# A change to a kernel

A Trainium2 kernel in Tile. Each change is traced through the code before it is run; then its result is given, and at the end why.

## The inputs

From the reference program:

~~~python
D_MODEL = 1024
BATCH = 1
SEQ = 256
DEPTH = 2
PLE_DIM = 256
DIFF_HEADS = 8
DIFF_HEAD_DIM = 64
DIFF_V_DIM = 2 * DIFF_HEAD_DIM
MLA_HEADS = 8
MLA_Q_RANK = 384
MLA_KV_RANK = 256
MLA_NOPE_DIM = 64
MLA_ROPE_DIM = 32
MLA_V_DIM = 64
ROPE_THETA = 10000.0
REL_BUCKETS = 32
REL_MAX_DIST = 128
DENSE_FF = 2816
N_EXPERTS = 8
TOP_K = 2
EXPERT_FF = 3584
EXPERT_BLOCK = 128
Q_BLOCK = 128
EPS = 1e-5
DEEPNORM_ALPHA = (2.0 * DEPTH) ** 0.25
DEEPNORM_BETA = (8.0 * DEPTH) ** -0.25
N_DENSE = (DEPTH + 1) // 2
N_MOE = DEPTH // 2
DIFF_Q_COLS = DIFF_HEADS * 2 * DIFF_HEAD_DIM
DIFF_K_COLS = DIFF_HEADS * 2 * DIFF_HEAD_DIM
DIFF_V_COLS = DIFF_HEADS * DIFF_V_DIM
GATE_COLS = 2 * D_MODEL
IN_SIZES = (DIFF_Q_COLS, DIFF_K_COLS, DIFF_V_COLS, MLA_Q_RANK, MLA_KV_RANK, MLA_ROPE_DIM, GATE_COLS)
IN_SPLIT_IDX = [sum(IN_SIZES[:j + 1]) for j in range(len(IN_SIZES) - 1)]
IN_COLS = sum(IN_SIZES)
D_FF = 2816
A_CHUNK = 128
A_GROUPS = 4
A_GROUP_DIM = 128
B_WINDOW = 128
C_HEADS = 4
def setup_inputs(seed=0):
    out = dict(first_inputs(seed))
    for name, value in second_inputs(seed + 1).items():
        if name != "x":
            out[name + "_2"] = value
    return out
def setup_inputs(seed=0):
    import zlib
    import numpy as np
    out = dict(_drawn_inputs(seed))
    spreads = {}
    factors = {'mla_kv_norm_g': 3.198, 'attn_sinks_2': 3.117, 'b_gate': 4.577}
    for name, (base, spread) in spreads.items():
        noise = np.random.default_rng([zlib.crc32(name.encode()), seed]).standard_normal(out[name].shape)
        drawn = base * np.exp(spread * noise) if base else spread * noise
        out[name] = __import__('jax').numpy.asarray(drawn.astype(out[name].dtype))
    for name, factor in factors.items():
        out[name] = (out[name] * factor).astype(out[name].dtype)
    return out
~~~

## The kernel

This version passes the check below. Parts that the changes do not touch are left out, as marked.

~~~python
import math
from contextlib import ExitStack, contextmanager
import numpy as np
import concourse.bacc as bacc
import concourse.bass as bass
import concourse.tile as tile
from concourse import mybir
from concourse.bass_utils import run_bass_kernel_spmd
F32 = mybir.dt.float32
F32R = mybir.dt.float32r
BF16 = mybir.dt.bfloat16
I32 = mybir.dt.int32
# ... lines 13 to 15 left out
P = 128
D = 1024
# ... lines 18 to 20 left out
SPLIT_BUFS = 6
LEAD = 2
# ... lines 23 to 33 stand in the diff
SB_EVERY = (2, 3)
SC_EVERY = 4
# ... lines 36 to 41 left out
LEAD_END = 5
LEAD_START = 5
# ... lines 44 to 50 stand in the diff
def host_constants():
    c = {}
# ... lines 53 to 64 left out
    half = 16
# ... lines 66 to 70 left out
    kk = np.arange(2 * P)
# ... lines 72 to 79 left out
    for off in (0, P):
        rows = []
# ... lines 82 to 98 left out
GAIN_AT = {}
# ... lines 100 to 110 left out
def small_operands(h):
# ... lines 112 to 119 left out
    by_key = pos.reshape(2, 4, 32).transpose(1, 0, 2).reshape(4, 64)
    si = np.concatenate([np.repeat(by_key, 32, 0), np.broadcast_to(pos, (P, 256)), pos.reshape(2, P).T], 1)
# ... lines 122 to 129 stand in the diff
        for ci, (a, b) in enumerate(chunks(n)):
            add((key, ci), name, idx, a, b)
    for i in range(2):
        for ci in range(6):
            add((i, "qkv", ci), "w_in", (i,), ci * 512, ci * 512 + 512)
        for ci in range(2):
# ... lines 136 to 138 left out
        full((i, "ukv"), "w_ukv", (i,), D)
        add((i, "ga", 1), "w_in", (i,), 4256, 4768)
        add((i, "gb", 0), "w_in", (i,), 4768, 5280)
        full((i, "bd"), "w_branch_diff", (i,), D)
        add((i, "gb", 1), "w_in", (i,), 5280, 5792)
        full((i, "bm"), "w_branch_mla", (i,), D)
        full((i, "wo"), "w_out", (i,), D)
        for ci in range(2):
            add((i, "pp", ci), "w_ple_proj", (i,), ci * 512, ci * 512 + 512)
        for ci in range(2):
            add((i, "pg", ci), "w_ple_gate", (i,), ci * 512, ci * 512 + 512)
        if i == 0:
            for ci, (a, b) in enumerate(chunks(2816)):
                add(("f1", ci), "dense_w1", (0,), a, b)
                add(("f3", ci), "dense_w3", (0,), a, b)
            full("f2", "dense_w2", (0,), D)
# ... lines 155 to 163 stand in the diff
            for ci, (a, b) in enumerate(chunks(2816)):
                add((l, tag, "a", ci), wi, (l,), a, b)
                add((l, tag, "b", ci), wi, (l,), 2816 + a, 2816 + b)
            full((l, tag, "o"), wo, (l,), D)
        ffn("F1", "ffn1_w_in_2", "ffn1_w_out_2")
        for key, a, b in (("au", 0, 512), ("av", 512, 1024), ("bq", 1024, 1536), ("bkv", 1536, 1792),
                          ("cq", 1792, 2304), ("ck", 2304, 2816), ("cv0", 2816, 3328), ("cv1", 3328, 3840),
                          ("cg0", 3840, 4352), ("cg1", 4352, 4864)):
            add((l, key), "w_in_2", (l,), a, b)
        for bi, br in enumerate(("a", "b", "c")):
# ... lines 174 to 176 left out
            full((l, "br" + br), "w_branch_%s_2" % br, (l,), D)
        full((l, "WO"), "w_out_2", (l,), D)
        ffn("F2", "ffn2_w_in_2", "ffn2_w_out_2")
    return out
def part_rows(n):
    return 2 if n > 256 else 4
# ... lines 183 to 189 stand in the diff
        g = []
        for k in range(0, kc, step):
            lk = min(step, kc - k)
# ... lines 193 to 209 stand in the diff
        self.loads = []
        self.splits = []
        self.index = {}
        self.next_load = 0
# ... lines 214 to 275 stand in the diff
            self.load()
# ... lines 277 to 294 stand in the diff
            hv = h[:, :sk * n].rearrange("p (k n) -> p k n", k=sk)
            lv = l[:, :sk * n].rearrange("p (k n) -> p k n", k=sk)
            i1 = nc.scalar.copy(hv, src)
            i2 = nc.vector.tensor_tensor(out=lv, in0=src, in1=hv.bitcast(F32), op=OP.subtract)
            if j == 0:
                m.tc.keep_in_program_order(i1)
            if self.pin:
                self.pin = False
                m.tc.keep_in_program_order(i2)
            self.ready[j] = (hv, lv)
            if last:
# ... lines 306 to 313 stand in the diff
        self.later = []
    def defer(self, fn, after=2):
        self.later.append([after, fn])
    def tick(self):
        for e in self.later:
            e[0] -= 1
        while self.later and self.later[0][0] <= 0:
            self.later.pop(0)[1]()
    def flush(self):
        while self.later:
            self.later.pop(0)[1]()
    def gemm(self, key, xT, hurry=False):
        m = self.m
        nc = m.nc
        ps = m.pmm.tile([P, 512], F32, name="mm", tag="mm")
        units = m.stream.index[key]
        for s in units:
            if hurry and s == units[-min(HURRY_AT, len(units))]:
                yield HURRY
            yield s
            li, kk, sk, k0, n, kc, last = m.stream.splits[s]
            wh, wl = m.stream.ready[s]
            for j in range(sk):
                k = k0 + j
# ... lines 338 to 341 left out
                nc.tensor.matmul(o, xl, wh[:, j, :], start=False, stop=(k == kc - 1))
            self.tick()
# ... lines 344 to 354 stand in the diff
                    m.nc.tensor.matmul(ps[c * 64:c * 64 + 64, :n], xT(k), w[:, c, j, :], start=(k == 0),
                                       stop=(k == kc - 1))
            m.stream.free(li)
            self.tick()
        return ps
def tview(groups):
    return lambda k: (groups[k // 4][:, 0, k % 4, :], groups[k // 4][:, 1, k % 4, :])
class Model:
    def __init__(self, tc, I, out, stop=None):
        self.tc = tc
        self.nc = tc.nc
        self.I = I
# ... lines 367 to 371 left out
    def after(self, *engines):
        with ExitStack() as cx:
            last = {}
# ... lines 375 to 391 left out
    def side(self, gen, every):
# ... lines 393 to 395 left out
    def side_tick(self):
        if not self.sides:
            return
        h = self.sides[0]
        h[2] += 1
        if h[2] >= h[1]:
            h[2] = 0
            self.side_step()
# ... lines 404 to 410 left out
    def drain(self, h):
        while h[0] is not None:
            self.side_step()
    def run_pair(self, g0, g1):
        S = self.stream
        def nxt(g):
# ... lines 417 to 420 left out
        cur = [nxt(g0), (BRK, 2)]
        gens = [g0, g1]
# ... lines 423 to 425 left out
        def step(i):
# ... lines 427 to 438 left out
        while cur[0] != DONE or cur[1] != DONE:
            d = pos[0] - pos[1]
            if cur[0] == HURRY:
                step(0)
            elif cur[1] == HURRY:
                step(1)
            elif isinstance(cur[1], tuple) and (d >= cur[1][1] or cur[0] == DONE or (cur[0] == BRK and d > 0)):
                step(1)
            elif isinstance(cur[0], int) and d < (cur[1][1] if isinstance(cur[1], tuple) else lead[0]):
                step(0)
            elif isinstance(cur[1], int) and d > 0:
                step(1)
            elif cur[0] == BRK and isinstance(cur[1], tuple):
                step(0)
            else:
                raise AssertionError((cur, pos))
# ... lines 455 to 463 stand in the diff
        return self.pst.tile(shape, dtype, name=name, tag="st")
    def kvt(self, shape, dtype=F32, name="kv"):
        return self.pkv.tile(shape, dtype, name=name, tag="kv")
    def sm(self, n, dtype=F32, name="sm"):
        return self.psm.tile([P, n], dtype, name=name, tag="sm")
    def aux(self, shape=(P, 512), name="aux"):
        return self.paux.tile(list(shape), F32, name=name, tag="aux")
    def bcast(self, row, n=D, name="bc"):
        t = self.A([P, n], F32, name=name) if n > 512 else self.st([P, n], F32, name=name)
        self.nc.gpsimd.dma_start(t, row.partition_broadcast(P))
        return t
# ... lines 475 to 482 left out
        for c1, c0 in ((-0.703952253, 0.703952253 * 2.38924456), (-0.50000012, 1.50000036)):
# ... lines 484 to 494 left out
    def meansq(self, st, n=1):
# ... lines 496 to 502 left out
    def T(self, src, k0, nk, gain=None, scale=None, dst=None):
        nc = self.nc
        tp = self.aux((P, 4, P), name="tp")
# ... lines 506 to 527 left out
    def Tplain(self, src, cols, width, dst, on_act):
        nc = self.nc
        tp = self.aux((P, 4, P), name="tp")
# ... lines 531 to 533 left out
        if on_act:
            nc.scalar.copy(dst, tp[:width, :n, :])
        else:
            nc.vector.tensor_copy(dst, tp[:width, :n, :])
    def staged(self, stages, n):
        for s in range(n + len(stages) - 1):
            for d in reversed(range(len(stages))):
                g = s - d
                if 0 <= g < n and stages[d] is not None:
                    stages[d](g)
            yield
    def plan(self):
# ... lines 546 to 568 stand in the diff
        self.c1 = c1
        self.ident = c1[:, :P]
# ... lines 571 to 574 left out
        nc.sync.dma_start(c1[:, :P], I["c1"][:, :P])
        self.X = []
        for t in range(2):
            x = self.A([P, D], F32, name="x0")
            for c in range(2 - t):
                w = D // (2 - t)
                nc.sync.dma_start(x[:, c * w:(c + 1) * w], I["x"][0, t * P:(t + 1) * P, c * w:(c + 1) * w])
# ... lines 582 to 592 left out
    def setup_side(self):
        nc, I = self.nc, self.I
        c1 = self.c1
# ... lines 596 to 603 left out
        for _ in range(SETUP_WAIT):
# ... lines 605 to 621 left out
        for i in range(2):
            r0, _ = GAIN_AT["diff_subln_g"]
# ... lines 624 to 634 left out
        for i in range(2):
            li = 0.8 - 0.6 * math.exp(-0.3 * i)
# ... lines 637 to 711 left out
        for kb, half in jobs:
# ... lines 713 to 732 left out
    def softmax_rows(self, s_ps, bias, rows, mx, sums, keys, init=None):
        nc = self.nc
        for ps, b, sb, c in rows:
# ... lines 736 to 739 left out
        nm = self.sm(n, name="nm")
        nc.vector.tensor_scalar(out=nm, in0=mx[:, :n], scalar1=-1.0, scalar2=None, op0=OP.mult)
        for ps, b, sb, c in rows:
            nc.scalar.activation(sb, sb, AF.Exp, bias=nm[:, c:c + 1], scale=1.0, accum_out=sums[:, c:c + 1])
        return nm
    def diff_attention(self, t, i, qT, kTs, vs, o):
        nc = self.nc
        nk = t + 1
        G = 4 // nk
        n = 8 // G
        keys = nk * P
        st = [{} for _ in range(n)]
# ... lines 752 to 761 left out
        def soft(g):
# ... lines 763 to 766 left out
            rows = [(d["s"][m][:, hh, :], self.bias[t](g * G + hh), d["a"][m][:, hh, :], m * G + hh)
# ... lines 768 to 786 left out
                    nc.tensor.transpose(d["tp"][:, hh * nk + kb, :], d["a"][0][:, hh, kb * P:(kb + 1) * P], self.ident)
# ... lines 788 to 819 left out
    def plain_attention(self, t, score_mm, bias, v_of, oT, nh, banks, init=None, sink=None):
        nc = self.nc
        nk = t + 1
        per = 4 // nk
        G = per * banks
        n = nh // G
        keys = nk * P
        st = [{} for _ in range(n)]
# ... lines 828 to 834 left out
        def soft(g):
# ... lines 836 to 839 left out
            rows = []
# ... lines 841 to 843 left out
            nm = self.softmax_rows(None, None, rows, mx, d["sum"], keys,
# ... lines 845 to 868 left out
                        nc.tensor.transpose(d["tp"][b][:, j * nk + kb, :], d["a"][b][:, j, kb * P:(kb + 1) * P],
                                            self.ident)
# ... lines 871 to 887 left out
        def out(g):
            d = st[g]
            n = per // 2
            for b in range(banks):
                k0 = (b * (nh // banks) + g * per) // 2
# ... lines 893 to 896 left out
    def layernorm(self, z, st, g, b, stats=None):
# ... lines 898 to 918 left out
    def ln_T(self, th, x, piece, gain=None):
        xg = [self.A([P, 2, 4, P], F32R, name="tg"), None]
        with self.tc.high_priority(offset=EV_PRIO):
# ... lines 922 to 931 left out
        if key not in self.sh:
# ... lines 933 to 949 left out
    def thread1(self, t):
        nc, I = self.nc, self.I
        th = Thread(self)
# ... lines 953 to 959 left out
        for i in range(2):
# ... lines 961 to 978 left out
            if t == 0 and i == 0:
                self.drain(self.t5)
# ... lines 981 to 1040 left out
            def toa(c):
                self.drain(da)
# ... lines 1043 to 1066 left out
            def tob():
                self.drain(ma[0])
# ... lines 1069 to 1152 left out
    def ffn_up(self, th, ka, kb, xT, rstd, n=2816):
        nc = self.nc
        hg = []
        for ci, c0 in enumerate(range(0, n, 512)):
# ... lines 1157 to 1174 left out
        ps = self.aux(name="lgp")
# ... lines 1176 to 1195 left out
    def routing(self):
        nc = self.nc
        lg = self.lg
        rank = self.pc.tile([P, 2, 8], F32, name="rank")
# ... lines 1200 to 1216 left out
        ps = self.aux(name="posp")
# ... lines 1218 to 1235 left out
        self.eid = self.pc.tile([P, 8], I32, name="eid")
        nc.vector.tensor_copy(self.eid, er)
# ... lines 1238 to 1246 stand in the diff
        nc.vector.tensor_scalar(out=g[:, 0:2], in0=ex, scalar1=1.0, scalar2=None, op0=OP.add)
        nc.vector.reciprocal(g[:, 0:2], g[:, 0:2])
# ... lines 1249 to 1264 left out
        nc.vector.tensor_scalar(out=cr[:, :BIG], in0=cr[:, :BIG], scalar1=-64.0, scalar2=None, op0=OP.add)
        cm = self.sm(1, name="cm")
        nc.vector.tensor_reduce(out=cm, in_=cr, axis=AX.X, op=OP.max)
# ... lines 1268 to 1274 stand in the diff
                                         op1=OP.mult)
    def gather(self, r):
        nc = self.nc
        s = self.kvt([P, 2, P], name="oh")
        self.onehot(s, self.iota, lambda t: self.rtab[:, 0, t, r:r + 1], lambda t: self.rtab[:, 1, t, r:r + 1])
        yield
        tp = self.aux((P, 4, P), name="ohp")
        for t in range(2):
# ... lines 1283 to 1289 stand in the diff
                for j in range(4):
                    k = c * 4 + j
                    for t in range(2):
                        nc.tensor.matmul(p[:, j, :], self.XM[t][:, k * P:(k + 1) * P], s[:, t, :], start=(t == 0),
                                         stop=(t == 1))
                gp.append(p)
                yield
                if c == 0:
                    nc.scalar.copy(sT, tp[:, 0:2, :])
            for p in gp:
                d = self.A([P, 2, 4, P], F32R, name="xe")
                nc.scalar.copy(d[:, 0], p)
                nc.vector.tensor_tensor(out=d[:, 1], in0=p, in1=d[:, 0].bitcast(F32), op=OP.subtract)
                xg.append(d)
        else:
            yield
            nc.scalar.copy(sT, tp[:, 0:2, :])
            tf = self.token_of_slot(tp)
            ti = self.sm(1, I32, name="toki")
            nc.vector.tensor_copy(ti, tf)
            rows = self.A([P, D], F32, name="rows")
            nc.gpsimd.indirect_dma_start(out=rows, out_offset=None, in_=self.xrows[:, :],
                                         in_offset=bass.IndirectOffsetOnAxis(ap=ti[:, 0:1], axis=0))
            for _ in range(GATHER_WAIT):
                yield
            for c in range(2):
                xg.append(self.A([P, 2, 4, P], F32R, name="xe"))
                self.T(rows, 4 * c, 4, dst=xg[c])
                yield
        self.EX[r] = (xg, sT)
    def token_of_slot(self, tp):
        nc = self.nc
        w = self.st([P, 2, P], name="tokw")
        for t in range(2):
            nc.vector.scalar_tensor_tensor(out=w[:, t, :], in0=self.iota, scalar=float(t * P), in1=tp[:, t, :],
                                           op0=OP.add, op1=OP.mult)
        tf = self.sm(1, name="tokf")
        nc.vector.tensor_reduce(out=tf, in_=w.rearrange("p t n -> p (t n)"), axis=AX.X, op=OP.add)
        return tf
    def gather64(self, r):
        nc = self.nc
        s = self.kvt([P, 2, 2, 64], name="oh")
        io = self.iota[:, None, :64].to_broadcast([P, 2, 64])
        self.onehot(s, io, lambda t: self.rtab[:, 0, t, r:r + 1], lambda t: self.rtab[:, 1, t, r:r + 1])
        yield
        tp = self.aux((P, 4, P), name="ohp")
        for t in range(2):
            nc.tensor.transpose(tp[:, t, :], s[:, t].rearrange("p h n -> p (h n)"), self.ident)
        yield
        half = (self.upper[:, 64:65], self.tril[:, 64:65])
        sT = []
        for h in range(2):
            d = self.kvt([P, 2, P], F32R, name="ohT")
            nc.scalar.activation(d, tp[:, 0:2, :], AF.Copy, scale=half[h])
            sT.append(d)
        tf = self.token_of_slot(tp)
        ti = self.sm(1, I32, name="toki")
        nc.vector.tensor_scalar(out=ti, in0=tf, scalar1=2.0, scalar2=half[1], op0=OP.mult, op1=OP.add)
        rows = self.st([P, 512], F32, name="rows")
        nc.gpsimd.indirect_dma_start(out=rows, out_offset=None,
                                     in_=self.xrows[:, :].rearrange("t (h n) -> (t h) n", h=2),
                                     in_offset=bass.IndirectOffsetOnAxis(ap=ti[:, 0:1], axis=0))
        for _ in range(GATHER_WAIT):
            yield
        x = self.A([P, 4, 2, 64], F32, name="xs")
        self.Tplain(rows, [rows[:, j * P:(j + 1) * P] for j in range(4)], P, x.rearrange("p j h n -> p j (h n)"), True)
# ... lines 1356 to 1371 stand in the diff
        nc = self.nc
# ... lines 1373 to 1379 stand in the diff
        nc = self.nc
        xg, sT = self.EX.pop(r)
        xT = tview(xg)
        hg = []
        side = None
        for ci in range(7):
            ps = yield from th.gemm((r, "e1", ci), xT)
            sl = self.st([P, 512], name="sl")
            nc.scalar.activation(sl, ps, AF.Silu)
            ps = yield from th.gemm((r, "e3", ci), xT)
            h = self.st([P, 512], name="h")
            nc.vector.tensor_tensor(out=h, in0=sl, in1=ps, op=OP.mult)
            hg.append(None)
            def tr(ci=ci, h=h, hg=hg):
                hg[ci] = self.T(h, 0, 4)
            th.defer(tr, 2)
            if ci == GATHER_AT and nxt is not None:
                side = self.gather_side(nxt)
        for ci in range(2):
            ps = yield from th.gemm((r, "e2", ci), lambda k: tview(hg)(k))
            y = self.A([P, 2, 512], F32R, name="y")
            nc.scalar.copy(y[:, 0, :], ps)
            nc.vector.tensor_tensor(out=y[:, 1, :], in0=ps, in1=y[:, 0, :].bitcast(F32), op=OP.subtract)
            def scatter(t, ci=ci, y=y):
                p = self.aux(name="scp")
                nc.tensor.matmul(p, sT[:, t, :], y[:, 0, :], start=True, stop=False)
                nc.tensor.matmul(p, sT[:, t, :], y[:, 1, :], start=False, stop=True)
                self.add_rows(t, ci * 512, ci * 512 + 512, p, r)
            th.defer(lambda f=scatter: f(0), 2)
# ... lines 1409 to 1422 stand in the diff
                if ci == 6:
                    nc.gpsimd.memset(h[64:P, :], 0.0)
                if ci % 4 == 0:
                    hT.append(self.A([P, 2, 4, 2, 64], F32, name="hT"))
            sl = self.st([P, 512], name="sl")
            nc.scalar.activation(sl[64:P, :], ps[0:64, :], AF.Silu)
            nc.vector.tensor_tensor(out=h[odd * 64:odd * 64 + 64, :], in0=sl[64:P, :], in1=ps[64:P, :], op=OP.mult)
            if odd or ci == 6:
                def tr(h=h, d=hT[-1], j=ci // 2 % 2):
                    self.Tplain(h, [h[:, q * P:(q + 1) * P] for q in range(4)], P,
# ... lines 1433 to 1439 stand in the diff
        ps = yield from th.gemm_pair((r, 7), hk)
        y = self.A([P, 2, 512], F32R, name="y")
        nc.scalar.copy(y[:, 0, :], ps)
# ... lines 1443 to 1455 stand in the diff
        tb = self.st([P, 6], F32, name="otab")
        ot = self.st([P, 3, 2, 8], name="ovt")
        s = self.kvt([P, 2, P], name="oh2")
        xg = [self.A([P, 4, P], name="oxe") for _ in range(2)]
        sT = self.A([P, 2, P], name="osT")
        hT = [self.A([P, 8, P], name="ohT") for _ in range(4)]
        wr = [self.A([P, 4, 256], name="owr") for _ in range(3)]
# ... lines 1463 to 1470 stand in the diff
            nc.vector.tensor_tensor(out=ot[:, 0], in0=ot[:, 0], in1=off[:, None, :].to_broadcast([P, 2, 8]), op=OP.add)
# ... lines 1472 to 1474 left out
            with tc.For_i(0, 8, 1) as e:
                nc.sync.dma_start(tb, self.dtab[bass.ds(e, 1)].rearrange("a p n -> (a p) n"))
                self.onehot(s, self.iota, lambda t: tb[:, t:t + 1], lambda t: tb[:, 2 + t:3 + t])
                for c in range(2):
                    p = self.aux((P, 4, P), name="gp")
# ... lines 1480 to 1486 stand in the diff
                def prod(w, rows, c0, lhs):
                    ps = self.pmm.tile([P, 512], F32, name="mm", tag="mm")
                    n = rows // P
                    for k in range(0, n, 4):
                        r = wr[turn[0] % 3]
                        turn[0] += 1
                        v = I[w].rearrange("(e g p k n) -> e g p k n", e=8, p=P, k=4, n=512)
                        g = c0 // 512 * (n // 4) + k // 4
                        nc.sync.dma_start(r, v[bass.ds(e, 1), g, :, :, c0 % 512:c0 % 512 + 256].rearrange(
# ... lines 1496 to 1500 left out
                for ci in range(14):
                    p1 = prod("expert_w1", D, ci * 256, lambda k: xg[k // 4][:, k % 4, :])
                    nc.scalar.activation(sl, p1[:, :256], AF.Silu)
                    p3 = prod("expert_w3", D, ci * 256, lambda k: xg[k // 4][:, k % 4, :])
# ... lines 1505 to 1507 left out
                for ci in range(4):
                    ps = prod("expert_w2", 3584, ci * 256, lambda k: hT[k // 8][:, k % 8, :])
                    nc.scalar.copy(y, ps[:, :256])
                    for t in range(2):
                        p = self.aux(name="scp")
                        nc.tensor.matmul(p[:, :256], sT[:, t, :], y, start=True, stop=True)
# ... lines 1514 to 1519 stand in the diff
        al = []
        for c in range(2):
            a = self.A([P, 4, 256], F32, name="alibi")
            self.tc.keep_in_program_order(nc.sync.dma_start(a, I["alibi"][:, c * 4:c * 4 + 4, :]))
            al.append(a)
        self.alibi = lambda h: al[h // 4][:, h % 4, :]
        self.decay = self.A([P, 2, 4, P], F32, name="decay")
        self.tc.keep_in_program_order(nc.sync.dma_start(self.decay, I["decay"]))
    def rms_stats(self, x, cols=D):
# ... lines 1529 to 1546 left out
    def thread2(self, t):
        nc, I = self.nc, self.I
        th = Thread(self)
# ... lines 1550 to 1558 left out
        def residual(key, hg, scale, nxt, hurry=False):
# ... lines 1560 to 1575 left out
        for l in range(2):
# ... lines 1577 to 1612 left out
            def start_swa():
                self.Tplain(bk, [bk[:, 0, :]], P, bkT, True)
                per = 4 // (t + 1)
# ... lines 1616 to 1623 left out
                sk = lay["sink"]
# ... lines 1625 to 1639 left out
            for c in range(2):
                ps = yield from th.gemm((l, "cv%d" % c), xT)
                nc.scalar.activation(cv[:, 2 * c:2 * c + 2, :].rearrange("p h e -> p (h e)"), ps, AF.Copy,
                                     scale=rs[:, 0:1])
# ... lines 1644 to 1655 left out
            for bi, br in enumerate("abc"):
# ... lines 1657 to 1665 left out
                if br == "a":
                    self.drain(sa)
                    yg = [self.T(ya, 0, 4, scale=0.5)]
                elif br == "b":
                    self.drain(sb[0])
                    yg = [ybT]
                else:
                    self.drain(sc)
# ... lines 1674 to 1701 left out
    def layer2_consts(self, l):
        nc, I = self.nc, self.I
# ... lines 1704 to 1717 left out
        for _ in range(3):
# ... lines 1719 to 1724 left out
        tp = self.aux(name="bstp")
# ... lines 1726 to 1739 left out
        ps = self.aux((P, 4, P), name="gmp")
# ... lines 1741 to 1789 left out
    def build(self, stop=None):
        tc = self.tc
        nc = self.nc
        with ExitStack() as cx:
# ... lines 1794 to 1803 left out
            self.pmm = pool("mm", 3, space=bass.MemoryType.PSUM)
            self.paux = pool("aux", 5, space=bass.MemoryType.PSUM)
            self.pd = pool("dram", 1, space=bass.MemoryType.DRAM)
# ... lines 1807 to 1811 left out
            self.XM, self.XA, self.EX = [None, None], [None, None], {}
            self.lg = self.pc.tile([P, 2, 8], F32, name="lgt")
            self.dtab = self.pd.tile([8, P, 6], F32, name="dtab")
            self.xrows = self.pd.tile([2 * P, D], F32, name="xrows")
# ... lines 1816 to 1822 stand in the diff
_INS = ["x", "p", "positions", "rel_bias_table", "w_in", "b_gate", "lambda_q1", "lambda_k1", "lambda_q2", "lambda_k2",
        "diff_subln_g", "mla_q_norm_g", "w_uq", "mla_kv_norm_g", "w_ukv", "w_branch_diff", "w_branch_mla", "w_out",
        "ln_mix_g", "ln_mix_b", "dense_w1", "dense_w3", "dense_w2", "router_w", "expert_w1", "expert_w3", "expert_w2",
        "w_ple_gate", "w_ple_proj", "ln_ffn_g", "ln_ffn_b", "ffn1_norm_2", "ffn1_w_in_2", "ffn1_w_out_2",
# ... lines 1827 to 1829 left out
def build(inputs):
# ... lines 1831 to 1833 left out
    SHAPES.update({n: a.shape for n, a in host.items()})
# ... lines 1835 to 1848 left out
~~~

## The check

Each version is built for the chip and then run in the instruction-level simulator with its race detector on. The run must end, and the outputs must be finite and agree with the reference within bounds. A version can fail by a data race, a semaphore race, a deadlock, NaN or inf, wrong values, a read of memory that it has not written, or a refusal by the build. The simulator fills memory that was never written with NaN and refuses most reads of bytes that still belong to an earlier tile. Tile gives a tile its slot at its first write; tiles of one tag take their slots in the order in which the code first writes them, while other ready work may be reordered; a deadlock over slots is found when the kernel is built.

## Change 1, to the kernel above

~~~diff
--- before.py
+++ after.py
@@ -23,11 +23,8 @@
 SLOTS = 23
 KV_BUFS = 4
 STAGES = 8
-SM_N = 2
-SM_END = 7
 TOA = 3
 TOB = 3
-SMALL_AT = 1
 EV_PRIO = 100
 DA_EVERY = (2, 2)
 SA_EVERY = 2
@@ -44,7 +41,9 @@
 HURRY_AT = 3
 AHEAD = 5
 BIG = 5
-ORDER = (0, 5, 1, 6, 2, 7, 3, 4)
+SMALL_FROM = 12
+SMALL_TO = 20
+SPLIT_LEAD = 2.5
 BRK = "brk"
 HURRY = "hurry"
 DONE = "done"
@@ -122,8 +121,8 @@
     return {"sf": np.ascontiguousarray(sf), "si": np.ascontiguousarray(si)}
 def weight_plan():
     out = []
-    def add(key, name, idx, c0, c1, small=0):
-        out.append((key, name, idx, c0, c1, small))
+    def add(key, name, idx, c0, c1):
+        out.append((key, name, idx, c0, c1))
     def chunks(n):
         return [(c, min(c + 512, n)) for c in range(0, n, 512)]
     def full(key, name, idx, n):
@@ -155,9 +154,8 @@
         else:
             for e in range(8):
                 for ci in range(7):
-                    small = [SM_N if SMALL_AT <= 7 * e + ci < SM_END else 0 for j in range(2)]
-                    add((e, "e1", ci), "expert_w1", (0, e), ci * 512, ci * 512 + 512, small[0])
-                    add((e, "e3", ci), "expert_w3", (0, e), ci * 512, ci * 512 + 512, small[1])
+                    add((e, "e1", ci), "expert_w1", (0, e), ci * 512, ci * 512 + 512)
+                    add((e, "e3", ci), "expert_w3", (0, e), ci * 512, ci * 512 + 512)
                 full((e, "e2"), "expert_w2", (0, e), D)
     for l in range(2):
         def ffn(tag, wi, wo):
@@ -183,7 +181,7 @@
 def weight_groups(shapes):
     out = []
     end = {}
-    for key, name, idx, c0, c1, small in weight_plan():
+    for key, name, idx, c0, c1 in weight_plan():
         kc = shapes[name][-2] // P
         n = c1 - c0
         step = 2 * part_rows(n)
@@ -193,17 +191,32 @@
             at = end.get(name, 0)
             g.append((at, k, lk))
             end[name] = at + P * lk * n
-        out.append((key, name, idx, c0, n, kc, small, g))
+        out.append((key, name, idx, c0, n, kc, g))
     return out, end
 def packed_weights(h):
     plan, end = weight_groups({n: a.shape for n, a in h.items()})
     packs = {n: np.empty(m, h[n].dtype) for n, m in end.items()}
-    for key, name, idx, c0, n, kc, small, groups in plan:
+    for key, name, idx, c0, n, kc, groups in plan:
         w = h[name][idx]
         for at, k, lk in groups:
             dst = packs[name][at:at + P * lk * n].reshape(P, lk, n)
             dst[:] = w[k * P:(k + lk) * P, c0:c0 + n].reshape(lk, P, n).transpose(1, 0, 2)
     return packs
+def chunk_loads(name, n, kc, groups):
+    out = []
+    per = part_rows(n)
+    for at, k, rows in groups:
+        units = [(kk, min(per, rows - kk), k + kk, n, kc, kk + per >= rows) for kk in range(0, rows, per)]
+        out.append(([(name, at, rows, 0, rows, n)], units))
+    return out
+def pair_loads(chunks):
+    out = []
+    kc = chunks[0][2]
+    for g, (_, k, rows) in enumerate(chunks[0][3]):
+        for j in range(0, rows, 2):
+            out.append(([(name, gr[g][0], rows, j, 2, n) for name, n, _, gr in chunks],
+                        [(None, 2, k + j, 512, kc, True)]))
+    return out
 class Stream:
     def __init__(self, m):
         self.m = m
@@ -214,62 +227,66 @@
         self.next_split = 0
         self.next_use = 0
         self.owed = 0
+        self.hold = None
         self.pin = True
         self.raw = {}
         self.ready = {}
-    def add(self, key, name, n, kc, small, groups, rank=None):
-        per = part_rows(n)
-        lst = []
-        for at, k, rows in groups:
-            lk = per if len(lst) < small else rows
-            for j in range(0, rows, lk):
-                li = len(self.loads)
-                self.loads.append(([(name, at, rows, j, lk, n)], lk < rows, rank))
-                kk = 0
-                while kk < lk:
-                    sk = min(per, lk - kk)
-                    lst.append(len(self.splits))
-                    self.splits.append((li, kk, sk, k + j + kk, n, kc, kk + sk == lk))
-                    kk += sk
+    def unit(self, key, li, kk, sk, k0, n, kc, last):
+        self.index.setdefault(key, []).append(len(self.splits))
+        self.splits.append((li, kk, sk, k0, n, kc, last))
+    def add(self, key, name, n, kc, groups):
         assert key not in self.index
-        self.index[key] = lst
-    def add_pair(self, key, chunks, kc, rank):
-        lst = []
-        for g in range(len(chunks[0][2])):
-            k, rows = chunks[0][2][g][1:]
-            for j in range(0, rows, 2):
-                li = len(self.loads)
-                self.loads.append(([(name, gr[g][0], rows, j, 2, n) for name, n, gr in chunks], False, rank))
-                lst.append(len(self.splits))
-                self.splits.append((li, None, 2, k + j, 512, kc, True))
-        assert key not in self.index
-        self.index[key] = lst
+        for pieces, units in chunk_loads(name, n, kc, groups):
+            self.loads.append((pieces, None))
+            for u in units:
+                self.unit(key, len(self.loads) - 1, *u)
+    def add_experts(self, one):
+        big, small = [], []
+        for r in range(8):
+            if r < BIG:
+                for k, (name, n, kc, groups) in one.items():
+                    big += [((r,) + k, r, pieces, units) for pieces, units in chunk_loads(name, n, kc, groups)]
+            else:
+                for ci in range(8):
+                    ab = [one["e1", ci], one["e3", ci]] if ci < 7 else [one["e2", 0], one["e2", 1]]
+                    small += [((r, ci), r, pieces, units) for pieces, units in pair_loads(ab)]
+        step = (len(big) - SMALL_FROM - SMALL_TO) / len(small)
+        work, load = [], []
+        for i, x in enumerate(big):
+            load.append((i - SPLIT_LEAD, x))
+            work += [(i + j / len(x[3]), x, u) for j, u in enumerate(x[3])]
+        for i, x in enumerate(small):
+            load.append((SMALL_FROM + i * step, x))
+            work += [(SMALL_FROM + i * step, x, u) for u in x[3]]
+        li = {}
+        for _, x in sorted(load, key=lambda a: a[0]):
+            li[id(x)] = len(self.loads)
+            self.loads.append((x[2], x[1]))
+        self.hold = len(self.splits) + 1
+        for _, x, u in sorted(work, key=lambda a: a[0]):
+            self.unit(x[0], li[id(x)], *u)
     def load(self, parts=1):
-        while self.next_load < len(self.loads):
-            li = self.next_load
-            pieces, small, rank = self.loads[li]
-            if rank is not None and rank not in self.m.expert:
-                self.owed += 1
-                return
-            self.next_load += 1
-            if small:
-                r = self.m.A([P, 1024], F32, name="raws")
+        if self.next_load == len(self.loads):
+            return
+        li = self.next_load
+        pieces, rank = self.loads[li]
+        if rank is not None and rank not in self.m.expert:
+            self.owed += 1
+            return
+        self.next_load += 1
+        r = self.m.praw.tile([P, 2048], F32, name="raw", tag="raw")
+        for i, (name, at, rows, j0, lk, n) in enumerate(pieces):
+            v = r[:, i * lk * n:(i + 1) * lk * n].rearrange("p (k n) -> p k n", k=lk)
+            if rank is None:
+                src = self.m.I[name][at:at + P * rows * n].rearrange("(p k n) -> p k n", p=P, k=rows)
             else:
-                r = self.m.praw.tile([P, 2048], F32, name="raw", tag="raw")
-            for i, (name, at, rows, j0, lk, n) in enumerate(pieces):
-                v = r[:, i * lk * n:(i + 1) * lk * n].rearrange("p (k n) -> p k n", k=lk)
-                if rank is None:
-                    src = self.m.I[name][at:at + P * rows * n].rearrange("(p k n) -> p k n", p=P, k=rows)
-                else:
-                    w = self.m.I[name].rearrange("(e q) -> e q", e=8)
-                    src = w[bass.ds(self.m.expert[rank], 1), at:at + P * rows * n].rearrange(
-                        "a (p k n) -> p (a k) n", p=P, k=rows)
-                q = lk // parts
-                for j in range(0, lk, q):
-                    self.m.nc.sync.dma_start(v[:, j:j + q], src[:, j0 + j:j0 + j + q])
-            self.raw[li] = r if len(pieces) > 1 else v
-            if not small:
-                return
+                w = self.m.I[name].rearrange("(e q) -> e q", e=8)
+                src = w[bass.ds(self.m.expert[rank], 1), at:at + P * rows * n].rearrange(
+                    "a (p k n) -> p (a k) n", p=P, k=rows)
+            q = lk // parts
+            for j in range(0, lk, q):
+                self.m.nc.sync.dma_start(v[:, j:j + q], src[:, j0 + j:j0 + j + q])
+        self.raw[li] = r if len(pieces) > 1 else v
     def pay(self):
         n, self.owed = self.owed, 0
         for _ in range(n):
@@ -277,18 +294,23 @@
     def start(self):
         for _ in range(RAW_BUFS - 1):
             self.load()
+    def ahead(self, j, n):
+        while n and j + 1 < len(self.splits):
+            j += 1
+            n -= self.splits[j][1] is not None
+        return j
     def need(self, idx):
         m = self.m
         nc = m.nc
         while self.next_split <= min(idx, len(self.splits) - 1):
             j = self.next_split
             li, kk, sk, k0, n, kc, last = self.splits[j]
-            if li not in self.raw:
+            if kk is None:
+                self.next_split += 1
+                continue
+            if li not in self.raw or j == self.hold:
                 return
             self.next_split += 1
-            if kk is None:
-                self.ready[j] = self.raw[li].rearrange("p (c k n) -> p c k n", c=2, k=sk)
-                continue
             src = self.raw[li][:, kk:kk + sk, :]
             h = m.pw.tile([P, 1024], F32R, name="wh", tag="wh")
             l = m.pw.tile([P, 1024], F32R, name="wl", tag="wl")
@@ -306,8 +328,7 @@
                 self.free(li)
     def free(self, li):
         del self.raw[li]
-        if not self.loads[li][1]:
-            self.load()
+        self.load()
 class Thread:
     def __init__(self, m):
         self.m = m
@@ -344,11 +365,11 @@
         return ps
     def gemm_pair(self, key, xT):
         m = self.m
-        ps = m.pmm.tile([P, 512], F32, name="mm", tag="mm")
+        ps = m.aux(name="pair")
         for s in m.stream.index[key]:
             yield s
             li, _, sk, k0, n, kc, _ = m.stream.splits[s]
-            w = m.stream.ready.pop(s)
+            w = m.stream.raw[li].rearrange("p (c k n) -> p c k n", c=2, k=sk)
             for j in range(sk):
                 k = k0 + j
                 for c in range(2):
@@ -455,9 +476,17 @@
     def run_one(self, g):
         for s in g:
             if isinstance(s, int):
-                self.stream.need(s + SPLIT_BUFS - 2)
+                self.stream.need(self.stream.ahead(s, SPLIT_BUFS - 2))
                 self.stream.next_use = s + 1
                 self.side_tick()
+    def run_merged(self, gens):
+        cur = [next(g, None) for g in gens]
+        while any(c is not None for c in cur):
+            i = min((c, i) for i, c in enumerate(cur) if c is not None)[1]
+            self.stream.need(self.stream.ahead(cur[i], SPLIT_BUFS - 2))
+            self.stream.next_use = cur[i] + 1
+            self.side_tick()
+            cur[i] = next(gens[i], None)
     def A(self, shape, dtype=F32, name="a"):
         return self.pa.tile(shape, dtype, name=name, tag="A")
     def st(self, shape, dtype=F32, name="st"):
@@ -546,23 +575,13 @@
         S = self.stream = Stream(self)
         self.expert = {}
         one = {}
-        for key, name, idx, c0, n, kc, small, groups in weight_groups(SHAPES)[0]:
+        for key, name, idx, c0, n, kc, groups in weight_groups(SHAPES)[0]:
             if not name.startswith("expert_"):
-                S.add(key, name, n, kc, small, groups)
-                continue
-            if idx[1] > 0:
-                continue
-            one[key[1:] if key[1] in ("e1", "e3") else ("e2", key[1])] = (name, n, kc, small, groups)
-            if ("e2", 1) not in one:
-                continue
-            for i, r in enumerate(ORDER):
-                if r < BIG:
-                    for k, (nm, nn, kk, sm, gr) in one.items():
-                        S.add((r,) + k, nm, nn, kk, sm if i == 0 else 0, gr, r)
-                else:
-                    for ci in range(8):
-                        ab = [one["e1", ci], one["e3", ci]] if ci < 7 else [one["e2", 0], one["e2", 1]]
-                        S.add_pair((r, ci), [(nm, nn, gr) for nm, nn, _, _, gr in ab], ab[0][2], r)
+                S.add(key, name, n, kc, groups)
+            elif idx[1] == 0:
+                one[key[1:] if key[1] in ("e1", "e3") else ("e2", key[1])] = (name, n, kc, groups)
+                if ("e2", 1) in one:
+                    S.add_experts(one)
     def setup(self):
         nc, I = self.nc, self.I
         c1 = self.pc.tile([P, C1_W], F32, name="c1")
@@ -1238,9 +1257,11 @@
         def reg(r):
             self.expert[r] = nc.values_load(self.eid[0:1, r:r + 1], engines=[mybir.EngineType.SP], min_val=0,
                                             max_val=7)
-        reg(ORDER[0])
+        reg(0)
         self.stream.pay()
-        for r in ORDER[1:]:
+        for r in range(BIG, 8):
+            reg(r)
+        for r in range(1, BIG):
             reg(r)
         yield
         g = self.sm(4, name="gw")
@@ -1268,7 +1289,8 @@
         self.cmax = self.pc.tile([P, 1], I32, name="cmax")
         nc.vector.tensor_copy(self.cmax, cm)
         yield
-        yield from self.gather(ORDER[0])
+        yield from self.gather(0)
+        self.stream.hold = None
     def onehot(self, s, io, pos, sel):
         for t in range(2):
             self.nc.vector.tensor_scalar(out=s[:, t, :], in0=io, scalar1=pos(t), scalar2=sel(t), op0=OP.is_equal,
@@ -1283,7 +1305,7 @@
             nc.tensor.transpose(tp[:, t, :], s[:, t, :], self.ident)
         sT = self.kvt([P, 2, P], F32R, name="ohT")
         xg = []
-        if r == ORDER[0]:
+        if r == 0:
             gp = []
             for c in range(2):
                 p = self.aux((P, 4, P), name="gp")
@@ -1356,16 +1378,25 @@
         yield
         self.EX[r] = (x, sT)
     def moe(self):
-        nc, I = self.nc, self.I
-        th = Thread(self)
         self.drain(self.route)
         self.xbs = self.pc.tile([P, 2, 4, 6], F32, name="xbs")
+        self.gathers = {BIG: self.gather_side(BIG)}
+        self.run_merged([self.larger(), self.smaller()])
         self.overflow()
-        self.lnf = [self.bcast(I["ln_ffn_g"][1]), self.bcast(I["ln_ffn_b"][1])]
-        for i, r in enumerate(ORDER):
-            nxt = ORDER[i + 1] if i < 7 else None
-            yield from (self.expert128 if r < BIG else self.expert64)(th, r, nxt)
+    def larger(self):
+        th = Thread(self)
+        for r in range(BIG):
+            if r == BIG - 1:
+                I = self.I
+                self.lnf = [self.bcast(I["ln_ffn_g"][1]), self.bcast(I["ln_ffn_b"][1])]
+            yield from self.expert128(th, r, r + 1 if r + 1 < BIG else None)
         th.flush()
+    def smaller(self):
+        th = Thread(self)
+        for r in range(BIG, 8):
+            yield from self.expert64(th, r, r + 1 if r < 7 else None)
+        th.flush()
+        self.small_done = True
     def gather_side(self, r):
         return self.side(self.gather(r) if r < BIG else self.gather64(r), GA_EVERY)
     def add_rows(self, t, a, b, p, r):
@@ -1373,7 +1404,8 @@
         z = self.XA[t][:, a:b]
         nc.vector.scalar_tensor_tensor(out=z, in0=p, scalar=self.rtab[:, 2, t, r:r + 1], in1=z, op0=OP.mult,
                                        op1=OP.add)
-        if r == ORDER[-1]:
+        if r == BIG - 1:
+            assert self.small_done
             for c in range(a // 256, b // 256):
                 nc.vector.bn_stats(self.xbs[:, t, c, :], self.XA[t][:, c * 256:(c + 1) * 256])
     def expert128(self, th, r, nxt):
@@ -1409,14 +1441,16 @@
             th.defer(lambda f=scatter: f(1), 3)
         if side is not None:
             self.drain(side)
+    def slots64(self, r):
+        if r not in self.EX:
+            self.drain(self.gathers[r])
+        return self.EX[r]
     def expert64(self, th, r, nxt):
         nc = self.nc
-        x, sT = self.EX.pop(r)
         hT = []
         h = None
-        side = None
         for ci in range(7):
-            ps = yield from th.gemm_pair((r, ci), lambda k: x[:, k % 4, k // 4, :])
+            ps = yield from th.gemm_pair((r, ci), lambda k: self.slots64(r)[0][:, k % 4, k // 4, :])
             odd = ci % 2
             if not odd:
                 h = self.st([P, 512], name="h")
@@ -1433,7 +1467,7 @@
                                 d[:, j].rearrange("p q c n -> p q (c n)"), True)
                 th.defer(tr, 1)
             if ci == GATHER_AT64 and nxt is not None:
-                side = self.gather_side(nxt)
+                self.gathers[nxt] = self.gather_side(nxt)
         def hk(k):
             ci, q = k // 4, k % 4
             return hT[ci // 4][:, ci // 2 % 2, q, ci % 2, :]
@@ -1443,13 +1477,12 @@
         nc.vector.tensor_tensor(out=y[:, 1, :], in0=ps, in1=y[:, 0, :].bitcast(F32), op=OP.subtract)
         def scatter(c, t):
             p = self.aux(name="scp")
+            sT = self.EX[r][1]
             nc.tensor.matmul(p, sT[c][:, t, :], y[:, 0, :], start=True, stop=False)
             nc.tensor.matmul(p, sT[c][:, t, :], y[:, 1, :], start=False, stop=True)
             self.add_rows(t, c * 512, c * 512 + 512, p, r)
         for n, (c, t) in enumerate(((0, 0), (0, 1), (1, 0), (1, 1))):
-            th.defer(lambda c=c, t=t: scatter(c, t), 2 + n)
-        if side is not None:
-            self.drain(side)
+            th.defer(lambda c=c, t=t: scatter(c, t), 1 + n // 2)
     def overflow(self):
         nc, tc, I = self.nc, self.tc, self.I
         cnt = nc.values_load(self.cmax[0:1, 0:1], min_val=0, max_val=256)
@@ -1463,8 +1496,11 @@
         sl = self.st([P, 256], name="sl")
         h = self.st([P, 256], name="h")
         y = self.st([P, 256], name="oy")
+        rows = [self.A([P, D], F32, name="orows") for _ in range(2)]
         turn = [0]
         with tc.If(cnt > 64):
+            for t in range(2):
+                nc.sync.dma_start(rows[t], self.xrows[t * P:(t + 1) * P, :])
             off = self.sm(8, name="off")
             nc.vector.tensor_scalar(out=off, in0=self.erank, scalar1=float(BIG), scalar2=64.0, op0=OP.is_ge, op1=OP.mult)
             nc.vector.tensor_copy(ot, self.tab)
@@ -1480,7 +1516,7 @@
                     for j in range(4):
                         k = c * 4 + j
                         for t in range(2):
-                            nc.tensor.matmul(p[:, j, :], self.XM[t][:, k * P:(k + 1) * P], s[:, t, :],
+                            nc.tensor.matmul(p[:, j, :], rows[t][:, k * P:(k + 1) * P], s[:, t, :],
                                              start=(t == 0), stop=(t == 1))
                     nc.scalar.copy(xg[c], p)
                 self.Tplain(s, [s[:, t, :] for t in range(2)], P, sT, True)
@@ -1514,6 +1550,9 @@
                         z = self.XA[t][:, ci * 256:(ci + 1) * 256]
                         nc.vector.scalar_tensor_tensor(out=z, in0=p[:, :256], scalar=tb[:, 4 + t:5 + t], in1=z,
                                                        op0=OP.mult, op1=OP.add)
+            for t in range(2):
+                for c in range(4):
+                    nc.vector.bn_stats(self.xbs[:, t, c, :], self.XA[t][:, c * 256:(c + 1) * 256])
     def setup2(self):
         I = self.I
         nc = self.nc
@@ -1816,7 +1855,7 @@
             self.plan()
             self.setup()
             self.run_pair(self.thread1(0), self.thread1(1))
-            self.run_one(self.moe())
+            self.moe()
             self.stream.pin = True
             self.run_pair(self.thread2(0), self.thread2(1))
 SHAPES = {}
~~~

### Trace

1. The hunks in order.
   - Constants: `SM_N`, `SM_END`, `SMALL_AT` and `ORDER` go; `SMALL_FROM`, `SMALL_TO` and `SPLIT_LEAD` come. `KV_BUFS = 4` stays.
   - `weight_plan`, `weight_groups`, `packed_weights`: the `small` field goes.
   - `chunk_loads`, `pair_loads`, `add_experts`: one merged order for tag "raw" and for the splits.
   - `load`, `free`: the small "raws" tiles in tag "A" go.
   - `ahead`, `hold`, `need`: pair units are skipped, not made ready.
   - `gemm_pair`: its accumulator moves from `pmm` to `paux` (5 banks) and it reads `raw[li]`.
   - `run_merged`, `moe`, `larger`, `smaller`: experts 0–4 and 5–7 interleave.
   - Routing and gather: registers in the order 0, 5, 6, 7, 1–4.
   - `expert64`, `slots64`, `gathers`: small gathers become side jobs drained at use; `EX[r]` is kept.
   - `overflow`: runs last, reads `rows` from `xrows`, repeats `bn_stats`.

2. Load sizes. A big chunk group is 4×512 = 2048 floats; a pair load is 2 pieces × 2×512 = 2048. Both fit `[P, 2048]`. Per big expert: e1 7×2, e3 7×2, e2 2×7 loads, so 42; five experts give 210. Per small expert: 7×4 + 14 = 42; three give 126. `step` is (210−32)/126 = 1.413. Both sides agree on keys: `(r,) + k` gives `(r, "e1", ci)` and `(r, "e2", ci)`.

3. Can a unit be used before it is loaded? With `ahead(s, 4)`, big load i has its last split emitted at position i−1.5, while its load key is i−2.5. A small load has its key at its use. With a constant number of loads outstanding, loads therefore lead frees whenever `RAW_BUFS` exceeds 2. First trip: 15 big loads (keys −2.5 to 11.5) precede the first small one at 12, which fits `reg(0)` then `pay()` for a modest `RAW_BUFS`; that value is left out. Closed as far as printed.

4. `hold`. It is the second expert unit, (0, e1, 0) unit 1, a big one. `need` stops there until `self.stream.hold = None` at the end of the route, and `moe` begins with `self.drain(self.route)`. Closed.

5. `small_done`. The last small unit is at 12 + 125×1.413 = 188.6, and `run_merged` then resumes `smaller`, which flushes and sets it. Expert 4's e2 starts at 168 + 28 = 196, so its first `add_rows` is later. The assertion holds.

6. `overflow`. `rows[t]` is written inside the `If` before its matmuls, from `xrows`, the same rows that `gather` indexes. The repeated `bn_stats` overwrite the earlier statistics after the additions. Dependencies are tracked through the tiles. Nothing wrong there.

7. The pair bank in "aux". One accumulator stays open for 4 or 14 units; a gather's `tp` stays open across a yield; the transposes and scatters are short. About three of five are open, and slots come from a free pool. This alone closes, but it leaves one fact for step 9: aux tiles are first written in code order.

8. Tag "kv", four slots going by `KV_BUFS` (the pool line is left out). Each big gather writes `s` (`name="oh"`) and one `ohT`; each small gather writes `s` and two `ohT` (`for h in range(2)`). An `ohT` lives until its expert's last scatter. Before the change, order 0, 5, 1, 6, 2, 7, 3, 4 never put two small experts in a row: a current 128 with a next 64 needs 1 + 2 plus `s`, which is 4; a current 64 with a next 128 needs 2 + 1 plus `s`, which is 4. Now a big expert, the next big one, a small one and the next small one overlap: 1 + 1 + 2 + 2 = 6, plus a transient `s`. Does this only stall, or can it not resolve?

9. Spans in merged position:
   - big 1 is 42–84, big 2 is 84–126, big 3 is 126–168;
   - small 5 is 12–69.9, small 6 is 71.3–129.3, small 7 starts at 130.7.

   Middle trip: gather(3) and gather64(7). Expert 2 launches gather(3) at a `ci` no later than 6, by 84 + 28 = 112. Expert 6 launches gather64(7) no later than its `ci` 6, by 71.3 + 28×1.413 = 111. `GATHER_AT`, `GATHER_AT64` and `GA_EVERY` are left out, so both sequences need a look. Held at that time: sT of 2, until scatters after 126, and the two of 6, until scatters deferred into expert 7 after 130.7. That is three slots.

   a. gather64(7) ahead of gather(3) in `sides`. `s7` takes the fourth slot and leaves it after its transposes; `d7a` takes it; `d7b` waits. `s3` comes behind `d7b` in tag order. `self.drain(side)` at the end of expert 2 puts all of gather(3) in the code before expert 2's final scatters. So the `tp` of gather(3), which transposes `s3`, is an aux tile ahead of those `scp` tiles. They cannot be written first until `tp` is; `tp` needs `s3`; `s3` needs `d7b`; `d7b` needs a release by those scatters or by expert 6's, which are later still. This is a cycle.

   b. gather(3) first. sT of 3 takes the fourth slot. `s7` then waits for a release by the scatters of 2 or 6. Its transposes into `tp` are coded ahead of those `scp` tiles whenever gather64(7) is stepped past its first yield before about 127. The same cycle follows.

10. Can (b) escape? It would need gather64(7) to be stepped past its first yield only after expert 2's scatters near 127.5. Between 112 and 126 the merged loop gives about 14×(2 + 0.71) = 38 side ticks, so gather(3) would have to use them all. That is possible only for a large `GA_EVERY` or `GATHER_WAIT`.

11. The first trips are under the same pressure. sT0, `d5a`, `d5b` and sT1 already fill four slots if gather(1) is coded before expert 0 ends, which its drain guarantees. A gather64(6) coded before about 42 would ask for a fifth slot while expert 0's scatters lie behind its `tp` in aux order. After 42, `d6b` waits on small 5's scatters near 71, and any gather(2) step before then stands behind it. An early `GATHER_AT` or `GATHER_AT64` closes the cycle here already.

12. Does reordering of ready work help? The blocked first writes are exactly those bound to code order within their tags, kv and aux, so passing other work by does not free them. Reordering covers the scalar and vector work only. The suspicion stands.

13. Tag "A" in brief: XA 2, hg 7, next xg 2, y 2, and small x, hT, y and next x at 5 give 18 of 23, with `lnf` arriving only in expert 4 when no next gather exists. No fault shown there, though other residents are unseen.

14. Weighing. Loading order, hold, statistics and overflow close. The merge raises the live one-hot tiles from four to six or more while `KV_BUFS = 4` is unchanged; in nearly every step order, two gathers' first writes wait for scatters coded after them. The forecast is a slot deadlock found when the kernel is built. The remaining doubt is the unseen side-step constants and the pool line.

Verdict before the run: it deadlocks (chance of passing: 22 in 100).

### Result

The version deadlocked.

~~~text
DeadlockException: Deadlock detected!
Tile oh_8450 (needed by I-8451, InstTensorScalarPtr from kernel.py::1296) is waiting for a slot of tag 'kv' of pool 'kv' (bufs=4); all of that tag's slots are held by ohT_7485, ohT_7627, ohT_7629, ohT_8061.
Tile raw_8752 (needed by I-8753, InstDMACopy from kernel.py::288) is waiting for a slot of tag 'raw' (without tag= or offset=, a tile's tag is its name) of pool 'raw' (bufs=4); all of that tag's slots are held by raw_8614, raw_8647, raw_8686, raw_8745.
If the tiles on a line above must be live at the same time, raise bufs= for their tag or give some of them another tag.
  line 1885, in kernel: nc, arrays = build(inputs)
  line 1881, in build: with tile.TileContext(nc) as tc:
~~~

## Trying a fix

Step 11 found this fault. `oh_8450` is the fifth request on `kv` (bufs=4), likely gather64(6)'s. `ohT_7627` and `ohT_7629` are evidently expert 5's pair; `ohT_7485` and `ohT_8061` belong to experts 0 and 1. Moving the small pairs to tag "A" leaves big masks plus one `oh`.

~~~diff
--- before.py
+++ after.py
@@ -1361,6 +1361,7 @@
         half = (self.upper[:, 64:65], self.tril[:, 64:65])
         sT = []
+        both = self.A([P, 2, 2, P], F32R, name="ohT2")
         for h in range(2):
-            d = self.kvt([P, 2, P], F32R, name="ohT")
+            d = both[:, h]
             nc.scalar.activation(d, tp[:, 0:2, :], AF.Copy, scale=half[h])
             sT.append(d)
~~~

Tag "kv" then holds at most the masks of two big experts and the one `oh` of the gather in progress, which fits four slots. The pair takes 2 KiB of an existing "A" slot, so SBUF does not grow. Two small experts add two live "A" tiles, about 20 of 23 by step 13's count. The main risks are residents of "A" that are not printed and a second slot cycle in "aux" or "st" that this one hid. Chance of passing: 70 in 100.

The patched version passed the check.

The run confirms that one `[P, 2, 2, P]` tile per small expert in tag "A" clears the deadlock with `bufs=4` kept; the patched version was not run on a chip. It cures the fault and keeps the merge, at the price of free "A" slots. It does not confirm the forecast's count in "A", which rests on residents not printed, nor which experts owned the four tiles, which the try guessed. The try's "Step 11 found this fault" is therefore also a guess, since step 9b has the same pattern of held tiles and a waiting `oh`.

## Why change 1 failed

A tile's first write waits while its tag's slots are all held, as the message shows. Tiles of one tag are first written in code order. If the scatter that would free a slot takes its `scp` tile behind the waiting gather's `tp` in tag "aux", no order resolves it. The message also has a tile of tag "raw" waiting; the patch left that tag alone and passed, so that tag needed no more slots. The old `ORDER` protected these lines: it never put two small experts in a row, so one pair, one big mask and one `oh` needed at most the four slots.

On a chip. The build stops while the instructions are being ordered, so no program exists and nothing reaches a chip.

The trace in hindsight. Steps 8, 9 and 11 decided it; the four held tiles and the waiting `oh` fit both step 11 and step 9b, and which experts met it is not shown. Step 9a has `d7b` waiting, but the blocked tile reported is an `oh`. Step 12's "Reordering covers the scalar and vector work only" is false: other ready work of any kind may be reordered. Steps 3, 9, 10, 11 and 13 rested on left-out constants or lines; step 8 took the pool size from `KV_BUFS`, which the message's `bufs=4` confirms. The patched version passed with two more live tiles allowed in "A", so step 13's finding of no fault there held with that addition.

To carry over. When a change lets two streams of work overlap, recount per tag the tiles live at once, current and next of each stream plus transients, against `bufs`, and check whether the uses that would release a slot wait, through the order of any tag, for the tile that has no slot.
